# A change to a kernel

A Trainium2 kernel in raw Bass. Each change is traced through the code before it is run; then its result is given, and at the end why.

## The inputs

From the reference program:

~~~python
D_MODEL = 1024
BATCH = 1
SEQ = 256
DEPTH = 1
HEAD_DIM = 64
N_SWA_HEADS = 8
N_SWA_KV = 2
WINDOW = 128
BLOCK = 128
N_DSA_HEADS = 4
N_IDX_HEADS = 4
IDX_DIM = 64
TOPK_MAX = 256
N_MEM_HEADS = 4
MEM_LEN = 256
N_BRANCH = 3
D_FF = 4 * D_MODEL
ROPE_THETA = 10000.0
EPS = 1e-6
SWA_WIDTH = N_SWA_HEADS * HEAD_DIM
SWA_KV_WIDTH = N_SWA_KV * HEAD_DIM
DSA_WIDTH = N_DSA_HEADS * HEAD_DIM
MEM_WIDTH = N_MEM_HEADS * HEAD_DIM
IN_SPLITS = (SWA_WIDTH, SWA_KV_WIDTH, SWA_KV_WIDTH,
             DSA_WIDTH, HEAD_DIM, HEAD_DIM,
             N_IDX_HEADS * IDX_DIM, IDX_DIM, N_IDX_HEADS,
             MEM_WIDTH, N_BRANCH * D_MODEL)
D_IN = sum(IN_SPLITS)
DEPTH_2 = 2
N_A_LAYERS = DEPTH_2 // 2
N_B_LAYERS = DEPTH_2 - N_A_LAYERS
DN_ALPHA = (2.0 * DEPTH_2) ** 0.25
DN_BETA = (8.0 * DEPTH_2) ** -0.25
LN_EPS = 1e-5
FFN_DIM = int(math.ceil(8 * D_MODEL / 3 / 256)) * 256
SGU_HIDDEN = 4 * D_MODEL
SGU_HALF = SGU_HIDDEN // 2
SGU_GROUPS = 8
SGU_CHUNK = 128
N_HEADS = 16
def setup_inputs(seed=0):
    out = dict(first_inputs(seed))
    for name, value in second_inputs(seed + 1).items():
        if name != "x":
            out[name + "_2"] = value
    return out
def setup_inputs(seed=0):
    import zlib
    import numpy as np
    out = dict(_drawn_inputs(seed))
    spreads = {}
    factors = {'g_mix': 3.291,
     'b_gate': 8.0,
     'sinks': 23.624,
     'g_mem': 8.0,
     'g_mlp': 3.131,
     'g_final': 2.758,
     'rel_table_2': 4.062,
     'sgu_ln_g_2': 8.0,
     'sgu_ln_b_2': 51.02,
     'sgu_b_s_2': 4.737,
     'cmp_b1_2': 22.891}
    for name, (base, spread) in spreads.items():
        noise = np.random.default_rng([zlib.crc32(name.encode()), seed]).standard_normal(out[name].shape)
        drawn = base * np.exp(spread * noise) if base else spread * noise
        out[name] = jnp.asarray(drawn.astype(out[name].dtype))
    for name, factor in factors.items():
        out[name] = (out[name] * factor).astype(out[name].dtype)
    return out
~~~

## The kernel

This version passes the check below. Parts that the changes do not touch are left out, as marked.

~~~python
from contextlib import ExitStack
import numpy as np
import concourse.bass as bass
from concourse import mybir
F32 = mybir.dt.float32
I32 = mybir.dt.int32
BF16 = mybir.dt.bfloat16
F32R = mybir.dt.float32r
ACT = mybir.ActivationFunctionType
ALU = mybir.AluOpType
AX = mybir.AxisListType
P = 128
S = 256
NB = S // P
D = 1024
KT = D // P
# ... lines 17 to 25 left out
BODY = 6
# ... lines 27 to 46 left out
NH, NG = 16, 4
# ... lines 48 to 51 left out
MLP_BODY, FFN_BODY = 3, 2
# ... lines 53 to 57 left out
def plan_units():
# ... lines 59 to 74 left out
    u += [("kv", i) for i in KV_ORDER]
    u += ffn(2)
    u += [("qg", 0)] + [("q", i) for i in range(4)] + [("wo", i) for i in range(4)]
    u += ffn(3)
    return u
N_PAIR = NH // 2
# ... lines 81 to 91 left out
def plan_tiles():
# ... lines 93 to 95 left out
    def half_norm(n, b):
        return [("n", n, b, h) for h in range(2)]
# ... lines 98 to 100 left out
    def mix(steps):
        out = []
        for s in steps:
            if s[0] == "G":
                out += [("g", 2 * s[1] + s[2])]
            elif s[0] == "T":
                out += [("T", s[1], p) for p in range(4)]
        return out
    names += half_norm(0, 0) + [("vec",)] + half_norm(0, 1)
# ... lines 110 to 112 left out
    names += [("g", 0)] + [("turn", i) for i in range(-(-N_TURN // 2))] + [("g", 1)]
# ... lines 114 to 116 left out
    names += [("m", 0), ("hm", 0), ("m", 1), ("hm", 1), ("rel",)] + [("m", c) for c in range(2, MLP_CHUNKS)]
    names += norm(3) + ffn(0) + [("wst", i) for i in range(2)]
    names += half_norm(4, 0) + [("sv", 0, 0)] + half_norm(4, 1) + [("sv", 1, 0), ("sv", 0, 1), ("sv", 1, 1)]
    names += [("sv", i, b) for i in range(2, 8) for b in range(NB)]
    names += [("su", i) for i in range(16)] + [("mix", i) for i in range(16)]
    names += norm(5) + ffn(1)
    names += half_norm(6, 0) + [("kv", 3, 0)] + half_norm(6, 1) + [("kv", 5, 0), ("kv", 3, 1), ("kv", 5, 1)]
    names += [("kT", s, f) for s in (0, 1, 2, 4) for f in range(2)]
# ... lines 125 to 134 stand in the diff
        if i == 2:
            names += [("ct", 1)]
    names += norm(8) + ffn(3) + norm(9)
    held, out, turn = [0] * 8, {}, 0
    for seq, name in enumerate(names):
        if name[0] == "m":
            bank = name[1] % MLP_BODY
# ... lines 142 to 153 stand in the diff
        elif name[0] == "ov" and name[1] < N_PAIR - 3:
            bank = 7
        else:
            bank, turn = turn % 4, turn + 1
        out[name] = (bank, held[bank], seq)
        held[bank] += 1
    return out
# ... lines 161 to 167 left out
SECOND = {("w3", 0, 0), ("sv", 1), ("w3", 1, 0), ("kv", 5), ("q", 0), ("w3", 3, 0)}
BY_POOL = SECOND | {("pdm", 1)}
def plan_split_slots():
    slots, turn = [], 0
    for name in ORDER:
# ... lines 173 to 176 left out
        else:
            slots.append(turn % SPLIT)
            turn += 1
# ... lines 180 to 183 left out
def by_token(name):
    if name[0] in ("w1", "w3"):
        return name[1] in TOK and name[2] == 0
    return name[0] in ("proj", "sv") or name in (("mu", 0), ("mu", 1), ("kv", KV_ORDER[0]), ("kv", KV_ORDER[1]))
# ... lines 188 to 200 left out
def width(name):
    return KT * (3 * NH if name == ("qg", 0) else UC)
# ... lines 203 to 205 left out
TILES = plan_tiles()
# ... lines 207 to 218 left out
for _s in MIX1:
# ... lines 220 to 222 left out
    elif _s[0] == "S":
# ... lines 224 to 229 left out
def two_blocks(nc, t, out):
    ctx = ExitStack()
    with ctx:
# ... lines 233 to 241 left out
        banks = [ctx.enter_context(nc.psum_tensor(f"bank{i}", [P, 512], F32)) for i in range(8)]
# ... lines 243 to 289 left out
        cmax = sb("cmax", [P, NH])
        csum = sb("csum", [P, NH])
        crcp = sb("crcp", [P, NH])
# ... lines 293 to 298 left out
        def take(at, *shape, of=None):
            n = int(np.prod(shape))
            a = (arena if of is None else of)[:, at[0]:at[0] + n]
            at[0] += n
            if len(shape) == 1:
                return a
            names = "abcd"[:len(shape)]
            return a.rearrange("p (%s) -> p %s" % (" ".join(names), " ".join(names)),
                               **{x: s for x, s in zip(names[:-1], shape[:-1])})
# ... lines 308 to 311 left out
        at = [0]
        memt = take(at, NB, D, of=shared_rows)
        vec_rows = take(at, D, of=shared_rows)[0:N_VEC]
        pe_rows = take(at, P, of=shared_rows)[0:32]
        b1_rows = take(at, P, of=shared_rows)[0:4]
        roped = take([0], NB, R_COLS, of=shared_rows)
        rel = [xn_flat.rearrange("p (h s) -> p h s", s=S), take([0], NH // 2, S, of=shared_rows)]
        at = [NH // 2 * S]
        pc = take(at, NB, NH, 32, of=shared_rows)
        pcT = take(at, NG, S, of=shared_rows)
        at = [2 * KT * S]
        rel_rows = take(at, NH)[0:33]
        onehot = take(at, N_REL)[0:33]
        rel_out = take(at, N_REL)
        rel_wide = take(at, P)[0:33]
        at = [2 * KT * S]
        proj = take(at, NB, C_GATE)
        qkT = take(at, N_TURN, S)
        rope_tmp = qkT[:].rearrange("p a s -> p (a s)")[:, 0:4 * NB * 10 * 32].rearrange(
            "p (x b h e) -> p x b h e", x=4, b=NB, h=10)
        gate_rest = take(at, 6, S)
        kmT = take(at, 2, S)
        vm = take(at, NB, S)
        isc = take(at, NB, S)
        maskD = take(at, NB, S)
# ... lines 337 to 340 left out
        at = [0]
        uT = take(at, 16, S)
        vtok = take(at, NB, SGU)
        ws = vtok[:, 0, 0:GROUPS * P].rearrange("p (g s) -> p g s", g=GROUPS)
        wsT = take(at, GROUPS, P)
        sgu_g = take(at, SGU)
        sgu_b = take(at, SGU)
        bs_bc = take(at, GROUPS * P)
        at = [0]
        qT = take(at, 8, S)
        prob_late = take(at, 8, S)
        k_cmp = take(at, 2, 2, 2, S)
        k_att = take(at, 2, 2, 2, S)
        vv = take(at, 2 * NB, NG, HD)
        cx_all = take(at, 2 * 16 * NG * 16)
        cx = cx_all.rearrange("p (s j g i) -> p s j g i", s=2, j=16, g=NG)
        prob = [cx_all.rearrange("p (k s) -> p k s", k=8), k_cmp.rearrange("p a b c s -> p (a b c) s"), prob_late,
                xn_flat.rearrange("p (k s) -> p k s", k=8)]
        hidc = take(at, 2, 2, NG, 32)
        kcT = take(at, NG, 2, 16)
        cmp_w = [a.rearrange("p a s -> p (a s)").rearrange("p (k c) -> p k c", k=KT) for a in (qT, prob_late)]
        vc = take(at, NG, 4 * HD)
# ... lines 363 to 369 stand in the diff
        mask_causal = const[:, K_CAUSAL:K_CAUSAL + S]
        freq = const[:, K_FREQ:K_FREQ + 32]
        row_valid = const[:, K_ROW:K_ROW + 1]
        arrived = [sem(f"arrived{i}") for i in range(SLOTS)]
        half_done = sem("half_done")
        unit_used = sem("unit_used")
        hi_ready = sem("hi_ready")
        split_ready = sem("split_ready")
        hT_rounded, hT_ready = sem("hT_rounded"), sem("hT_ready")
        tile_done = sem("tile_done")
# ... lines 380 to 416 left out
        def tile_ready(eng, name):
            eng.wait_ge(tile_done, TILES[name][2] + 1)
            return bank_of(name)
        def tile_copied(eng, name):
            eng.wait_ge(tile_read[TILES[name][0]], TILES[name][1] + 1)
        def frees(name):
            return tile_read[TILES[name][0]]
# ... lines 424 to 431 left out
        def parts(name, k):
            return [r.rearrange("p (k c) -> p k c", k=k) for r in halves(SPLITS[name], width(name))]
        def chained(eng, step):
            count = [0]
            def link(ins):
                ins.then_inc(step, 1)
                count[0] += 1
                eng.wait_ge(step, count[0])
# ... lines 440 to 442 left out
        def attention(n):
            tiles = []
            if n < 2:
                for h in range(8):
                    kv, j = h // 4, h % 4
                    part = slice(64 * kv, 64 * kv + 64)
                    w = P * (n + 1)
                    tiles.append((qkT[part, T_QS + j, n * P:(n + 1) * P], qkT[part, T_KS, 0:w], w,
                                  mask_swa[:, S - w:S], 0.125, sinks[:, h:h + 1],
                                  [proj[:, k, C_VS + kv * HD:C_VS + (kv + 1) * HD] for k in range(n + 1)],
# ... lines 453 to 487 left out
        def _(sp):
# ... lines 489 to 557 left out
            def second_cmp():
                sp.wait_ge(cmp_used, 1)
                load_cmp(1, 0)
                sp.wait_ge(tile_done, TILES[("cr", 0)][2] + 1)
# ... lines 562 to 617 left out
        def _(pe):
# ... lines 619 to 622 left out
            def settle(ins):
                if owed[0]:
                    ins.then_inc(unit_used, owed[0])
                    owed[0] = 0
            def open_tile(name):
                b, held, _ = TILES[name]
                if held:
                    pe.wait_ge(tile_read[b], held)
                return banks[b]
            def have(name):
                if name in SPLITS:
                    pe.wait_ge(split_ready, AHEAD + SPLITS[name] + 1)
                else:
                    u = UNITS[name]
                    pe.wait_ge(arrived[u % SLOTS], arrival(u))
            def turn(o, a, n=P):
                return pe.transpose(o, a, ident[0:n, 0:n])
            def passes(k, last):
                return ((0, 0, k == 0, False), (0, 1, False, False), (1, 0, False, k == last))
            def up_T_split(o, unit, c0, n, norm=None, act=both_hT):
                for k in range(KT):
                    if norm is not None:
                        normed(norm, NB - 1, k)
                    for w, a, start, stop in passes(k, KT - 1):
                        ins = mm(o, unit[w][:, k, c0:c0 + n], act[a][:, k, :], start, stop)
                        if start:
                            settle(ins)
                return ins
            def up_tok_split(o, unit, n, b, norm=None, act=both_hT, turns=None, hidden=None):
                for k in range(KT):
                    if norm is not None:
                        normed(norm, b, k)
                    if turns is not None and k in (4, 6):
                        turn_rows(turns, 1, (k - 4) // 2)
                    if hidden is not None and k == 6:
                        hidden(0)
                    for w, a, start, stop in passes(k, KT - 1):
                        ins = mm(o, act[a][:, k, b * P:(b + 1) * P], unit[w][:, k, 0:n], start, stop)
                        if start:
                            settle(ins)
                return ins
# ... lines 664 to 681 left out
            def down_last(before, last, n):
                units = [before]
                def add(u, b, h, ks=range(2)):
# ... lines 685 to 694 left out
                add(1, 0, 0).then_inc(half_done, 1)
                add(1, 0, 1).then_inc(half_done, 1)
                add(0, 1, 0)
                add(1, 1, 0).then_inc(half_done, 1)
                add(0, 1, 1).then_inc(unit_used, 1)
# ... lines 700 to 758 left out
            turn(o[:, V_PE:V_PE + 32], pe_rows, 32).then_inc(tile_done, 1)
            norm(0, 1)
            keep_warm(WARM_FIRST)
            for i in range(N_PROJ):
                have(("proj", i))
                for b in range(NB):
                    o = open_tile(("p", i, b))
                    up_tok_split(o[:, 0:UC], parts(("proj", i), KT), UC, b, None if i else 0).then_inc(tile_done, 1)
# ... lines 767 to 771 left out
            for f in range(2):
                o = open_tile(("mk", f))
                up_T_split(o[:, 0:S], parts(("memkv", 0), KT), f * P, P, None if f else 1, both_two).then_inc(tile_done, 1)
            owed[0] += 1
            have(("memkv", 1))
            for b in range(NB):
                o = open_tile(("mv", b))
                up_tok_split(o[:, 0:S], parts(("memkv", 1), KT), S, b, None, both_two).then_inc(tile_done, 1)
            owed[0] += 1
            def gate(i, f):
                have(("gate", i))
                o = open_tile(("g", 2 * i + f))
                up_T_split(o[:, 0:S], parts(("gate", i), KT), f * P, P).then_inc(tile_done, 1)
# ... lines 785 to 788 left out
                o = open_tile(("turn", i))
# ... lines 790 to 798 left out
                tile_copied(pe, ("turn", i))
# ... lines 800 to 972 left out
            def ffn(f, between=None):
# ... lines 974 to 977 left out
                def up_w3(tiles, w3):
                    for ft in range(2):
                        up_T_split(tiles[ft][:, S:2 * S], w3, ft * P, P).then_inc(tile_done, 1)
# ... lines 981 to 992 left out
                def first_by_tokens(n):
# ... lines 994 to 997 left out
                    up_tok_split(o[:, S:2 * S], parts(("w3", f, 0), KT), UC, 0, turns=n).then_inc(tile_done, 1)
# ... lines 999 to 1001 left out
                    up_tok_split(o[:, S:2 * S], parts(("w3", f, 0), KT), UC, 1).then_inc(tile_done, 1)
# ... lines 1003 to 1072 left out
            def first_two(units, tiles, n):
                for j in range(2):
                    have(units[j])
                    o = open_tile(tiles[j][0])
                    up_tok_split(o[:, 0:S], parts(units[j], KT), S, 0, None if j else n,
                                 turns=n if j else None).then_inc(tile_done, 1)
                for j in range(2):
                    o = open_tile(tiles[j][1])
                    up_tok_split(o[:, 0:S], parts(units[j], KT), S, 1, None if j else n).then_inc(tile_done, 1)
# ... lines 1082 to 1088 left out
            for i in range(2, 8):
                have(("sv", i))
                for b in range(NB):
                    o = open_tile(("sv", i, b))
                    up_tok_split(o[:, 0:S], parts(("sv", i), KT), S, b).then_inc(tile_done, 1)
                owed[0] += 1
            for i in range(8):
                have(("su", i))
                for f in range(2):
                    o = open_tile(("su", 2 * i + f))
                    up_T_split(o[:, 0:S], parts(("su", i), KT), f * P, P).then_inc(tile_done, 1)
                owed[0] += 1
            tile_copied(pe, ("wst", 0))
            tile_copied(pe, ("wst", 1))
            pe.wait_ge(v_ready, NB)
            def mix(ft):
                g = ft // 2
                o = open_tile(("mix", ft))
                for b in range(NB):
                    ins = mm(o[:, b * P:(b + 1) * P], vtok[:, b, ft * P:(ft + 1) * P], wsT[:, g, :], True, True)
                    settle(ins)
# ... lines 1110 to 1113 left out
            def gated_unit(i):
                have(("so", i))
                pe.wait_ge(hid_ready, MLP_CHUNKS + FFN_CHUNKS + i + 1)
                return parts(("so", i), 2), hidden_chunk(i % MLP_BODY)
# ... lines 1118 to 1123 left out
            first_two([("kv", s) for s in (3, 5)], [[("kv", s, b) for b in range(NB)] for s in (3, 5)], 6)
            for s in KV_ORDER[2:]:
                have(("kv", s))
                tiles = [open_tile(("kT", s, f)) for f in range(2)]
                for f in range(2):
                    up_T_split(tiles[f][:, 0:S], parts(("kv", s), KT), f * P, P).then_inc(tile_done, 1)
                owed[0] += 1
            def compress(s):
                o = open_tile(("cr", s))
                pe.wait_ge(cx_ready, s + 1)
                for h in range(2):
                    pe.wait_ge(cmp_in[h], 16 * (s + 1))
                    for j in range(8):
# ... lines 1137 to 1139 left out
                        if j < 7:
                            settle(ins)
                    ins.then_inc(tile_done if h else cmp_used, 1)
            def turn_compressed(s):
                tile_copied(pe, ("cr", s))
                for m in range(2):
                    o = open_tile(("ch", s, m))
# ... lines 1147 to 1158 left out
            for m in range(2):
                tile_copied(pe, ("ch", 0, m))
            o = open_tile(("ck",))
            for half in range(2):
                for m in range(2):
                    ins = mm(o[half * 64:half * 64 + 64, 0:P], cw2[:, 0, m, :],
                             hidc[:, 0, m].rearrange("p g i -> p (g i)"), m == 0, m == 1)
                    settle(ins)
            ins.then_inc(tile_done, 1)
            for m in range(2):
                tile_copied(pe, ("ch", 1, m))
            o = open_tile(("cv",))
            for r in range(4):
                for g in range(NG):
                    for m in range(2):
# ... lines 1174 to 1196 stand in the diff
                for br in range(2):
                    for hh in range(2):
                        p = 2 * b + hh
                        h, g, _, part, w = pair_tile(i, p)
                        if br == 0 and 4 * i + p >= 3:
                            pe.wait_ge(score_taken, 4 * i + p - 2)
                        ins = mm(pair_bank(i, p)[:, br * S:br * S + w], qT[part, i, b * P:(b + 1) * P],
                                 keys(2 + br, h % 2 != g % 2)[part, g // 2, 0:w], True, True)
                        if br == 0:
                            settle(ins)
                        else:
                            ins.then_inc(scored, 1)
            def compressed_scores(c):
                for i in range(4 * c, 4 * c + 4):
                    tile_copied(pe, ("q", i))
                o = open_tile(("cs", c))
                for b in range(NB):
                    for i in range(4):
                        ins = mm(o[:, b * P + i * 32:b * P + (i + 1) * 32], qT[:, 4 * c + i, b * P:(b + 1) * P],
                                 kcT[:, (4 * c + i) // 2].rearrange("p f i -> p (f i)"), True, True)
                        settle(ins)
                ins.then_inc(tile_done, 1)
            def compressed_probs(c):
                o = open_tile(("ct", c))
                pe.wait_ge(pc_ready, c + 1)
                for g in range(2):
                    for b in range(NB):
                        ins = turn(o[:, (g * NB + b) * P:(g * NB + b + 1) * P],
                                   pc[:, b, 8 * c + 4 * g:8 * c + 4 * g + 4, :].rearrange("p h i -> p (h i)"))
                        settle(ins)
                ins.then_inc(tile_done, 1)
            def pair_probs(i):
                for p in range(4):
                    o = open_tile(("pt", i, p))
                    pe.wait_ge(probs_ready, 4 * i + p + 1)
                    for br in range(2):
                        for k in range(p // 2 + 1):
                            ins = turn(o[:, (br * 2 + k) * P:(br * 2 + k + 1) * P],
                                       prob[pair_place(i)][:, 2 * p + br, k * P:(k + 1) * P])
                            settle(ins)
                    ins.then_inc(tile_done, 1)
            def pair_values(i):
                tile_copied(pe, ("ct", i // 4))
                for p in range(4):
                    tile_copied(pe, ("pt", i, p))
                o = open_tile(("ov", i))
                g = i // 2
                heads = [o[64 * hh:64 * hh + 64, 0:S] for hh in range(2)]
                for hh in range(2):
                    r = (2 * i + hh) % 4
                    settle(mm(heads[hh], vc[:, g, r * HD:(r + 1) * HD], pcT[:, g, :], True, False))
# ... lines 1248 to 1251 left out
                    for hh in range(2):
                        ins = mm(heads[hh], vv[:, br * NB, g, :], probT[:, hh:4:2, br, 0, :], False, br == 1)
                ins.then_inc(tile_done, 1)
            def wo(i):
                have(("wo", i))
                pe.wait_ge(attended_ready, 2 * i + 2)
                return parts(("wo", i), 2), features(i)
# ... lines 1259 to 1272 stand in the diff
            compressed_scores(0)
            queries(5)
            pair_probs(0)
            queries(6)
            compressed_probs(0)
            for b in range(NB):
                pair_scores(2, b)
# ... lines 1280 to 1294 left out
            tile_copied(pe, ("ov", N_PAIR - 4))
# ... lines 1296 to 1308 left out
        def _(act):
# ... lines 1310 to 1319 left out
            def round_unit(name, i=None, offset=0):
# ... lines 1321 to 1328 left out
                elif name == ("so", 7):
# ... lines 1330 to 1339 left out
            def gain(n, b, h):
# ... lines 1341 to 1343 left out
                o = tile_ready(act, name)
                for k in range(4):
# ... lines 1346 to 1348 left out
                    ins = act.activation(hT_tmp[:, kt, b * P:(b + 1) * P], o[:, k * P:(k + 1) * P], ACT.Identity,
                                         bias=bias, scale=g)
                ins.then_inc(frees(name), 1)
            def round_half(n, b, h):
                hi = both_two[0] if n == 1 else hT_hi
                tile_copied(act, ("n", n, b, h))
# ... lines 1355 to 1369 left out
            def round_turned(n, b):
                for h in range(2):
                    o = tile_ready(act, ("n", n, b, h))
# ... lines 1373 to 1384 left out
            def copy_tile(name, dst, cols=S, scale=None):
# ... lines 1386 to 1390 left out
                ins.then_inc(frees(name), 1)
# ... lines 1392 to 1419 left out
            def gate(i, f):
# ... lines 1421 to 1423 left out
                act.activation(gate_tile(f), o[:, 0:S], ACT.Tanh, scale=0.5,
                               bias=colv[:, row:row + 1]).then_inc(frees(("g", f)), 1)
# ... lines 1426 to 1428 left out
                copy_tile(("turn", i), qkT[:, 2 * i:2 * i + n, :].rearrange("p a s -> p (a s)"), n * S)
# ... lines 1430 to 1440 left out
            def copy_probs(n):
                tiles = attention(n)
                for p in range(4):
# ... lines 1444 to 1449 left out
                    act.activation(dst, src, ACT.Copy).then_inc(frees(("T", n, p)), 1)
# ... lines 1451 to 1468 left out
            for ft in range(KT):
                act.wait_ge(merged_raw, ft + 1)
                act.activation(hT_hi[:, ft, :], gate_tile(ft), ACT.Copy, scale=0.5).then_inc(merged_rounded, 1)
# ... lines 1472 to 1479 left out
            def mlp():
# ... lines 1481 to 1483 left out
                def relu(c):
                    bank, _, seq = TILES[("m", c)]
# ... lines 1486 to 1511 left out
            def ffn(f, following, between=None):
                first = ("w1", f, 1)
                def silu(c, ft):
                    bank, _, seq = TILES[("f", f, c, ft)]
                    activate(bank, seq + 1, ACT.Silu, S)
                def silu_in_turn(k, ft, i):
                    bank, _, seq = TILES[("f", f, FFN_BODY + k, ft)]
# ... lines 1519 to 1567 left out
            def gelu_v(i, b):
                o = tile_ready(act, ("sv", i, b))
                act.activation(vtok[:, b, i * UC:(i + 1) * UC], o[:, 0:S], ACT.Gelu).then_inc(frees(("sv", i, b)), 1)
# ... lines 1571 to 1580 left out
            for i in range(8):
                for f in range(2):
                    o = tile_ready(act, ("su", 2 * i + f))
                    act.activation(uT[:, 2 * i + f, :], o[:, 0:S], ACT.Gelu).then_inc(frees(("su", 2 * i + f)), 1)
# ... lines 1585 to 1595 left out
            ffn(1, (("kv", 3), ("kv", 5)))
            def copy_values(s, b):
                o = tile_ready(act, ("kv", s, b))
                act.activation(vv[:, (s - 3) // 2 * NB + b, :, 0:HD], o[:, 0:S].rearrange("p (g d) -> p g d", g=NG),
                               ACT.Copy).then_inc(frees(("kv", s, b)), 1)
            norm(6, ("kv", 0), lambda: copy_values(3, 0))
            copy_values(5, 0)
            copy_values(3, 1)
            round_unit(("kv", 1))
            copy_values(5, 1)
            round_unit(("kv", 2))
            key_slot = {0: 0, 1: 1, 2: 2, 4: 3}
            for s in KV_ORDER[2:]:
                for f in range(2):
                    copy_tile(("kT", s, f), keys(key_slot[s], 0)[:, f, :])
                tile_copied(act, ("kT", s, 1))
# ... lines 1612 to 1614 left out
                if s == 0:
                    round_unit(("kv", 4))
# ... lines 1617 to 1619 left out
            def compressed(s):
                for m in range(2):
                    o = tile_ready(act, ("ch", s, m))
                    act.activation(hidc[:, s, m, :, 0:N_CMP], o[:, 0:HD].rearrange("p (g i) -> p g i", g=NG)[:, :, 0:N_CMP],
                                   ACT.Gelu, bias=colv[:, V_B1 + 2 * s + m:V_B1 + 2 * s + m + 1]).then_inc(
                                       frees(("ch", s, m)), 1)
            def copy_raw(s):
                o = tile_ready(act, ("cr", s))
                act.activation(hid_tok[:, s, :], o[:, 0:S], ACT.Copy).then_inc(frees(("cr", s)), 1)
# ... lines 1629 to 1635 left out
            ffn(2, (("qg", 0), ("q", 0)), compression)
            def copy_compressed():
                o = tile_ready(act, ("ck",))
                for half in range(2):
                    part = slice(64 * half, 64 * half + 64)
                    ins = act.activation(kcT[part, :, half, :],
                                         o[part, 0:P].rearrange("p (g i) -> p g i", g=NG)[:, :, 0:16], ACT.Copy)
                ins.then_inc(frees(("ck",)), 1)
            norm(7, ("q", 1), copy_compressed)
            o = tile_ready(act, ("cv",))
            for r in range(4):
                part = slice(32 * r, 32 * r + 32)
                ins = act.activation(vc[part, :, r * HD:(r + 1) * HD], o[part, 0:S].rearrange("p (g d) -> p g d", g=NG),
# ... lines 1649 to 1655 stand in the diff
                m = i % PROBS
                for p in pairs:
                    act.wait_ge(score_taken, 4 * i + p + 1)
                    for k in (2 * p, 2 * p + 1):
                        s = prob[pair_place(i)][:, k, 0:P * (p // 2 + 1)]
                        ins = act.activation(s, s, ACT.Exp, bias=neg_max[:, m, k:k + 1], scale=-1.0,
                                             accum_out=row_sum[:, m, k:k + 1])
                if p == 3:
                    ins.then_inc(exps_ready, 1)
            def pair_probs(i):
                for p in range(4):
                    o = tile_ready(act, ("pt", i, p))
                    w = P * (p // 2 + 1)
                    act.activation(probT[:, p].rearrange("p a k q -> p a (k q)")[:, :, 0:w],
                                   o[:, :].rearrange("p (a s) -> p a s", a=2)[:, :, 0:w],
                                   ACT.Copy).then_inc(frees(("pt", i, p)), 1)
# ... lines 1672 to 1675 left out
            def compressed_probs(c):
                o = tile_ready(act, ("ct", c))
                act.activation(pcT[:, 2 * c:2 * c + 2, :].rearrange("p g q -> p (g q)"), o[:, :],
                               ACT.Copy).then_inc(frees(("ct", c)), 1)
            def round_attended(i):
                if i == 0:
                    act.wait_ge(unit_used, UNITS[("q", 3)] + 1)
                o = tile_ready(act, ("ov", i))
# ... lines 1684 to 1703 left out
            for i in range(1, N_PAIR):
# ... lines 1705 to 1708 left out
                elif i + 2 < N_PAIR:
# ... lines 1710 to 1727 left out
        def _(dve):
            link = chained(dve, dve_step)
            dve.sem_inc(split_ready, AHEAD)
            def angles():
# ... lines 1732 to 1734 left out
                for b in range(NB):
                    ins = dve.tensor_scalar(ang[:, 0, b, :], freq, pos_f[:, b:b + 1], None, ALU.mult)
                link(ins)
                magic = 1.5 * 2.0 ** 23
                link(dve.tensor_scalar(ang[:, 1], ang[:, 0], 1.0 / (2 * np.pi), magic, ALU.mult, ALU.add))
                link(dve.tensor_scalar(ang[:, 1], ang[:, 1], magic, None, ALU.subtract))
                rest = 2 * np.pi
                for k in range(4):
                    part = float(np.round(rest * 2.0 ** (5 + 8 * k)) / 2.0 ** (5 + 8 * k)) if k < 3 else float(np.float32(rest))
                    rest -= part
                    link(dve.scalar_tensor_tensor(out=ang[:, 0], in0=ang[:, 1], scalar=-part, in1=ang[:, 0],
                                                  op0=ALU.mult, op1=ALU.add))
                pi = float(np.nextafter(np.float32(np.pi), np.float32(0)))
                link(dve.tensor_scalar(ang[:, 2], ang[:, 0], pi, -pi, ALU.min, ALU.max))
                link(dve.scalar_tensor_tensor(out=ang[:, 1], in0=ang[:, 2], scalar=-1.0, in1=ang[:, 2],
                                              op0=ALU.mult, op1=ALU.max))
                dve.tensor_scalar(ang[:, 3], ang[:, 1], -1.0, float(np.pi / 2), ALU.mult, ALU.add).then_inc(angle_ready, 1)
# ... lines 1752 to 1761 left out
            def norm_rows(n):
# ... lines 1763 to 1765 left out
                for b in range(NB):
# ... lines 1767 to 1772 left out
                    dve.scalar_tensor_tensor(out=msq[:, b:b + 1], in0=mv[:, b, 0:1], scalar=mv[:, b, 0:1],
                                             in1=mv[:, b, 1:2], op0=ALU.mult, op1=ALU.add).then_inc(var_ready, 1)
# ... lines 1775 to 1780 left out
                    dve.tensor_scalar(xn[:, b, :], src[:, b, :], rstd[:, b:b + 1], None, ALU.mult).then_inc(xn_ready, 2)
            def norm_turned(n):
                hi, lo = both_two if n == 1 else both_hT
                def gain(h):
# ... lines 1785 to 1790 left out
                    ins.then_inc(frees(name), 1)
# ... lines 1792 to 1815 left out
            def add(n, b, h):
# ... lines 1817 to 1847 left out
            def low_turned(n, b, h):
# ... lines 1849 to 1852 left out
                dve.tensor_tensor(hT_lo[place], o[:, :].rearrange("p (k s) -> p k s", k=4),
                                  hT_hi[place].bitcast(F32), ALU.subtract).then_inc(frees(name), 1)
# ... lines 1855 to 1871 left out
            dve.tensor_copy(colv[:], o[:, 0:N_COLV]).then_inc(frees(("vec",)), 1)
# ... lines 1873 to 1948 left out
            def maxima(n, half):
# ... lines 1950 to 1953 left out
                for p in both(n, half):
# ... lines 1955 to 1957 left out
                    for a in range(2):
                        k = 2 * p + a
                        _, _, w, addend, scale, first = tiles[k][:6]
# ... lines 1961 to 2031 left out
            for j in range(KT // 2):
                o = tile_ready(dve, ("mw", j))
                gated_branch(2 * j, o[:, 0:S])
                gated_branch(2 * j + 1, o[:, S:2 * S]).then_inc(frees(("mw", j)), 1)
# ... lines 2036 to 2038 left out
            for ft in range(KT):
# ... lines 2040 to 2043 left out
                dve.sem_inc(frees(("mg", ft)), 1)
# ... lines 2045 to 2061 left out
            def mlp():
                first = ("mu", 1)
                def hidden(c, i=None):
                    if i is None:
                        b, held, _ = TILES[("m", c)]
                        t0, t6, turn = 0, 0, 0
                    else:
                        b, held, _ = TILES[("m", MLP_BODY + c)]
                        t0, t6, turn, held = i * MLP_BODY, i * BODY, i, held - 1
# ... lines 2071 to 2073 left out
                    dve.tensor_tensor(hid[:, x, :], act_out[:, b, :], banks[b][:, :], ALU.mult).then_inc(tile_read[b], 1)
                    dve.wait_ge(tile_read[b], turn + (held + 1))
                    split_hidden(t0 + (c + 1 - 2), (hid[:, x, :], hid_hi[:, x], hid_lo[:, x])).then_inc(hid_ready, 1)
                def by_tokens(c):
                    name = ("m", c)
                    bank = TILES[name][0]
                    dve.wait_ge(act_ready, c + 1)
                    dve.tensor_tensor(hid[:, c, :], act_out[:, bank, :], banks[bank][:, :], ALU.mult).then_inc(frees(name), 1)
                def low_hidden(c):
                    o = tile_ready(dve, ("hm", c))
                    dve.wait_ge(ht_rounded, c + 1)
                    dve.tensor_tensor(hid_lo[:, c].rearrange("p f s -> p (f s)"), o[:, :],
                                      hid_hi[:, c].rearrange("p f s -> p (f s)").bitcast(F32),
                                      ALU.subtract).then_inc(frees(("hm", c)), 1)
# ... lines 2088 to 2093 left out
                dve.tensor_copy(rel_wide.rearrange("p (h r) -> p h r", h=NH),
                                rel_rows.unsqueeze(2).to_broadcast([33, NH, P // NH])).then_inc(rel_wide_ready, 1)
# ... lines 2096 to 2101 left out
                dve.tensor_copy(rel_out, o[:, 0:N_REL]).then_inc(frees(("rel",)), 1)
# ... lines 2103 to 2117 left out
            def ffn(f, following):
# ... lines 2119 to 2121 left out
                def by_tokens(b):
                    bank = TILES[("f", f, 0, b)][0]
                    dve.wait_ge(act_ready, base + b + 1)
                    dve.scalar_tensor_tensor(out=hid_tok[:, b, :], in0=act_out[:, bank, 0:S], scalar=0.5,
                                             in1=banks[bank][:, S:2 * S], op0=ALU.mult,
                                             op1=ALU.mult).then_inc(tile_read[bank], 1)
                def low_hidden():
                    o = tile_ready(dve, ("ht", f))
                    dve.wait_ge(ht_rounded, 2 + sorted(TOK).index(f) + 1)
                    dve.tensor_tensor(hid_lo[:, 0].rearrange("p f s -> p (f s)"), o[:, :],
                                      hid_hi[:, 0].rearrange("p f s -> p (f s)").bitcast(F32),
                                      ALU.subtract).then_inc(frees(("ht", f)), 1)
                    tile_copied(dve, ("ht", f))
                    dve.sem_inc(hid_ready, 1)
                def hidden(c, ft, i=None):
                    if i is None:
                        b, held, _ = TILES[("f", f, c, ft)]
                        t4, t6, turn = 0, 0, 0
                    else:
                        b, held, _ = TILES[("f", f, FFN_BODY + c, ft)]
                        t4, t6, turn, held = i * 2 * FFN_BODY, i * BODY, i, held - 1
# ... lines 2143 to 2147 left out
                    dve.scalar_tensor_tensor(out=raw, in0=act_out[:, b, 0:S], scalar=0.5, in1=banks[b][:, S:2 * S],
                                             op0=ALU.mult, op1=ALU.mult).then_inc(tile_read[b], 1)
                    dve.wait_ge(tile_read[b], turn + (held + 1))
# ... lines 2151 to 2205 left out
            for b in range(NB):
# ... lines 2207 to 2215 left out
                dve.tensor_tensor(vtok[:, b, :], vtok[:, b, :], sgu_b, ALU.add).then_inc(v_ready, 1)
            low_unit(rest_units.pop(0))
            def gated(i):
                if i >= MLP_BODY:
                    dve.wait_ge(unit_used, UNITS[("so", i - MLP_BODY)] + 1)
                for ft in (2 * i, 2 * i + 1):
# ... lines 2222 to 2225 left out
                    dve.tensor_tensor(raw.rearrange("p (b s) -> p b s", s=P), o[:, 0:S].rearrange("p (b s) -> p b s", s=P),
                                      bias, ALU.add).then_inc(frees(("mix", ft)), 1)
# ... lines 2228 to 2242 left out
            ffn(1, ("kv", 3))
            norm(6)
            low_unit(("kv", 0))
            low_unit(("kv", 1))
            low_unit(("kv", 2))
            low_unit(("kv", 4))
            dve.wait_ge(fills, 4)
            for s in range(2):
                tile_copied(dve, ("kT", s, 1))
                dve.wait_ge(k_swapped[s], 32)
                for g in range(NG):
                    for odd in range(2):
# ... lines 2255 to 2258 left out
                        for half in range(2):
                            ins = dve.tensor_tensor(cx[part, s, 8 * half:8 * half + 8, g, 0:N_CMP],
                                                    rows[:, :, half:half + N_CMP], pe_col[:, 8 * half:8 * half + 8, :],
                                                    ALU.add)
# ... lines 2263 to 2266 left out
            ffn(2, ("qg", 0))
            norm(7)
            def pair_maxima(i, b):
# ... lines 2270 to 2272 left out
                for p in (2 * b, 2 * b + 1):
                    h, _, _, _, w = pair_tile(i, p)
                    dve.wait_ge(scored, 4 * i + p + 1)
                    for br in range(2):
                        k = 2 * p + br
                        ins = dve.tensor_tensor_reduce(prob[pair_place(i)][:, k, 0:w], pair_bank(i, p)[:, br * S:br * S + w],
                                                       rel[h // 8][:, h % 8, S - w:S], -1.0, -GONE, ALU.add, ALU.min,
                                                       neg_max[:, m, k:k + 1])
                    ins.then_inc(score_taken, 1)
            def compressed_maxima(c):
                o = tile_ready(dve, ("cs", c))
                for b in range(NB):
                    w = CMP_KEYS[b]
                    first = (P if b == 0 else 0) + 31
                    ins = dve.tensor_tensor(sc[:, c, b, :, 0:w],
                                            o[:, b * P:(b + 1) * P].rearrange("p (h i) -> p h i", i=16)[:, :, 0:w],
                                            rel[c][:, :, first:first + 16 * (w - 1) + 1:16], ALU.add)
                ins.then_inc(frees(("cs", c)), 1)
                tile_copied(dve, ("cs", c))
                v = sc[:, c].rearrange("p b h i -> p (b h) i")[:, :, 0:N_CMP]
                link(dve.tensor_reduce(cmax[:], v, AX.X, ALU.max))
                dve.tensor_tensor(v, v, cmax[:].unsqueeze(2).to_broadcast([P, NH, N_CMP]),
                                  ALU.subtract).then_inc(cscore_ready, 1)
            def compressed_weights(c):
                dve.wait_ge(cexp_ready, c + 1)
                v = sc[:, c].rearrange("p b h i -> p (b h) i")[:, :, 0:N_CMP]
                link(dve.tensor_reduce(csum[:], v, AX.X, ALU.add))
                link(dve.reciprocal(crcp[:], csum[:]))
                gates = nsa_g.rearrange("p b (h r) -> p b h r", r=3)[:, :, 8 * c:8 * c + 8, 0]
                r = crcp[:].rearrange("p (b h) -> p b h", b=NB)
                link(dve.tensor_tensor(r, r, gates, ALU.mult))
                link(dve.tensor_scalar(r[:, 0], r[:, 0], row_valid, None, ALU.mult))
                for b in range(NB):
                    ins = dve.tensor_tensor(pc[:, b, 8 * c:8 * c + 8, 0:N_CMP], sc[:, c, b, :, 0:N_CMP],
                                            r[:, b].unsqueeze(2).to_broadcast([P, 8, N_CMP]), ALU.mult)
                ins.then_inc(pc_ready, 1)
            def pair_normalize(i):
# ... lines 2310 to 2313 left out
                g = nsa_g[:, :, 6 * i:6 * i + 6].rearrange("p b (h r) -> p b h r", h=2)[:, :, :, 1:3]
                link(dve.tensor_tensor(r, r, g, ALU.mult))
                for k in range(8):
                    s = prob[pair_place(i)][:, k, 0:P * (k // 4 + 1)]
                    ins = dve.tensor_scalar(s, s, row_rcp[:, m, k:k + 1], None, ALU.mult)
                    if k % 2:
                        ins.then_inc(probs_ready, 1)
            def low_attended(i):
                dve.wait_ge(attended_rounded, i + 1)
                o = tile_ready(dve, ("ov", i))
                dve.tensor_tensor(hT_lo[:, i, :], o[:, 0:S], hT_hi[:, i, :].bitcast(F32),
                                  ALU.subtract).then_inc(frees(("ov", i)), 1)
                tile_copied(dve, ("ov", i))
                dve.sem_inc(attended_ready, 1)
            low_unit(("q", 1))
            low_unit(("q", 2))
            dve.wait_ge(rel_back[0], 16)
            dve.wait_ge(unit_used, UNITS[("w2", 2, FFN_CHUNKS - 1)] + 1)
# ... lines 2332 to 2341 stand in the diff
            pair_normalize(0)
            compressed_maxima(0)
            compressed_weights(0)
            pair_normalize(1)
            for b in range(NB):
                pair_maxima(2, b)
            low_unit(("wo", 0))
            pair_maxima(3, 0)
# ... lines 2350 to 2378 left out
        def _(pool):
# ... lines 2380 to 2406 left out
            for ft in range(KT):
                pool.wait_ge(gated_parts, ft + 1)
                link(pool.tensor_tensor(gate_tile(ft), gate_tile(ft), gate_tile(8 + ft), ALU.add))
                pool.tensor_tensor(gate_tile(ft), gate_tile(ft), gate_tile(16 + ft), ALU.add).then_inc(merged_raw, 1)
# ... lines 2411 to 2416 left out
            tile_copied(pool, ("rel",))
            copies = NH // REL_PARTS
            rows = rel_dram.ap().rearrange("h (r i) n -> (h r) i n", r=P // NH)
# ... lines 2420 to 2430 left out
            pool.dma_start(rel[0], bass.AP(rel_dram, P - 1, [[N_REL - 1, P], [P * N_REL, NH // 2], [1, S]])
# ... lines 2432 to 2459 left out
            pool.dma_start(rel[1], bass.AP(rel_dram, P - 1 + NH // 2 * P * N_REL,
                                           [[N_REL - 1, P], [P * N_REL, NH // 2], [1, S]])).then_inc(rel_back[1], 16)
# ... lines 2462 to 2501 left out
~~~

## The check

Each version is built for the chip and then run in the instruction-level simulator with its race detector on. The run must end, and the outputs must be finite and agree with the reference within bounds. A version can fail by a data race, a semaphore race, a deadlock, NaN or inf, wrong values, a read of memory that it has not written, or a refusal by the build. The simulator fills memory that was never written with NaN and refuses most reads of bytes that still belong to an earlier tile.

## Change 1, to the kernel above

~~~diff
--- before.py
+++ after.py
@@ -125,10 +125,10 @@
     third = ffn(2)
     names += [("cr", 0)] + [("ch", 0, m) for m in range(2)] + third[0:2]
     names += [("cr", 1)] + [("ch", 1, m) for m in range(2)] + third[2:]
-    names += half_norm(7, 0) + [("ck",), ("cv",)] + half_norm(7, 1)
+    names += half_norm(7, 0) + [("ck",), ("cv",)] + half_norm(7, 1) + [("qg",)]
     def probs(i):
         return [("pt", i, p) for p in range(4)]
-    names += [("qg",)] + [("q", i) for i in range(4)] + [("qt",), ("q", 4), ("cs", 0), ("q", 5)] + probs(0)
+    names += [("q", i) for i in range(4)] + [("q", 4), ("cs", 0), ("q", 5)] + probs(0)
     names += [("q", 6), ("ct", 0), ("ov", 0), ("q", 7), ("cs", 1)]
     for i in range(1, N_PAIR):
         names += probs(i) + [("ov", i)]
@@ -142,12 +142,12 @@
         elif name[0:2] == ("n", 2):
             bank = 2 + name[3]
         elif name[0] == "hm":
-            bank = 3 - name[1]
+            bank = 0 if name[1] else 3
         elif name[0] == "rel":
             bank = 3
         elif name[0] == "vec":
             bank = 5
-        elif name == ("cr", 1):
+        elif name in (("cr", 1), ("qg",)):
             bank = 4
         elif name[0:2] == ("ch", 1):
             bank = 5 + name[2]
@@ -363,7 +363,6 @@
         sc = take(at, 2, NB, 8, 16)
         cw2 = take(at, 2, 2, HD)
         nsa_g = take(at, NB, 3 * NH)
-        nsa_gT = take(at, S)[0:3 * NH, :]
         rel_dram = nc.dram_tensor("rel_scratch", (NH, P, N_REL), F32, kind="Internal")
         ident = const[:, K_ID:K_ID + P]
         mask_swa = const[:, K_SWA:K_SWA + S]
@@ -1174,23 +1173,17 @@
                         ins = mm(o[32 * r:32 * r + 32, g * HD:(g + 1) * HD], hidc[:, 1, m, g, :], cw2[:, 1, m, :],
                                  m == 0, m == 1)
             ins.then_inc(tile_done, 1)
+            have(("qg", 0))
+            gates = open_tile(("qg",))
+            up_tok_split(gates[:, 0:3 * NH], parts(("qg", 0), KT), 3 * NH, 0, 7)
             rest_of_norm(7)
-            have(("qg", 0))
-            o = open_tile(("qg",))
-            up_T_split(o[0:3 * NH, 0:S], parts(("qg", 0), KT), 0, 3 * NH, 7).then_inc(tile_done, 1)
+            up_tok_split(gates[:, 3 * NH:6 * NH], parts(("qg", 0), KT), 3 * NH, 1, 7).then_inc(tile_done, 1)
             owed[0] += 1
             def queries(i):
                 have(("q", i // 2))
                 o = open_tile(("q", i))
                 up_T_split(o[:, 0:S], parts(("q", i // 2), KT), i % 2 * P, P).then_inc(tile_done, 1)
                 owed[0] += i % 2
-            def gate_rows():
-                tile_copied(pe, ("qg",))
-                o = open_tile(("qt",))
-                for b in range(NB):
-                    ins = turn(o[:, b * 3 * NH:(b + 1) * 3 * NH], nsa_gT[:, b * P:(b + 1) * P], 3 * NH)
-                    settle(ins)
-                ins.then_inc(tile_done, 1)
             def pair_scores(i, b):
                 if b == 0:
                     tile_copied(pe, ("q", i))
@@ -1259,14 +1252,13 @@
             queries(0)
             queries(1)
             queries(2)
-            for name in (("kT", 2, 1), ("kT", 4, 1), ("kv", 5, 1), ("ck",), ("cv",)):
+            for name in (("kT", 2, 1), ("kT", 4, 1), ("kv", 5, 1), ("ck",), ("cv",), ("qg",)):
                 tile_copied(pe, name)
             for k in (2, 3):
                 pe.wait_ge(k_swapped[k], 32)
             for b in range(NB):
                 pair_scores(0, b)
             queries(3)
-            gate_rows()
             queries(4)
             for b in range(NB):
                 pair_scores(1, b)
@@ -1649,7 +1641,8 @@
                                      ACT.Copy)
             ins.then_inc(frees(("cv",)), 1)
             o = tile_ready(act, ("qg",))
-            act.activation(nsa_gT, o[0:3 * NH, 0:S], ACT.Tanh, scale=0.5).then_inc(frees(("qg",)), 1)
+            act.activation(nsa_g.rearrange("p b c -> p (b c)"), o[:, 0:NB * 3 * NH], ACT.Tanh,
+                           scale=0.5).then_inc(frees(("qg",)), 1)
             def queries(i):
                 copy_tile(("q", i), qT[:, i, :], scale=HD ** -0.5)
             def pair_exps(i, pairs=range(4)):
@@ -2332,10 +2325,8 @@
             for b in range(NB):
                 pair_maxima(0, b)
             low_unit(("q", 3))
-            o = tile_ready(dve, ("qt",))
-            dve.tensor_scalar(nsa_g.rearrange("p b c -> p (b c)"), o[:, 0:NB * 3 * NH], 1.0, 0.5,
-                              ALU.add, ALU.mult).then_inc(frees(("qt",)), 1)
-            tile_copied(dve, ("qt",))
+            tile_copied(dve, ("qg",))
+            link(dve.tensor_scalar(nsa_g, nsa_g, 1.0, 0.5, ALU.add, ALU.mult))
             dve.wait_ge(fills, 5)
             for b in range(NB):
                 pair_maxima(1, b)
~~~

### Trace

1. The diff in order.
 - `plan_tiles`: `("qg",)` stays right after `half_norm(7, 1)`, and `("qt",)` goes.
 - `("hm", 1)` moves from bank 2 to bank 0, and `("qg",)` moves to bank 4, out of the `turn` rotation.
 - `nsa_gT` is dropped.
 - PE: `qg` is computed by tokens in two halves, columns 0:48 before `rest_of_norm(7)` and 48:96 after. `gate_rows` goes. `tile_copied` of `("qg",)` joins the list before `pair_scores(0)`.
 - ACT: Tanh writes `nsa_g` directly, 96 columns.
 - DVE: waits for `qg` and scales `nsa_g` in place under `link`.

2. Does the `tile_done` order still match the names? `tile_ready` waits for `TILES[name][2] + 1` on one counter, so PE must increment in list order. The list gives ck, cv, n(7,1,0), n(7,1,1), qg, q0..q3, q4, cs0, q5. PE runs cv, then the first gate half with no increment, then `rest_of_norm(7)`, then the second half with `.then_inc(tile_done, 1)`, then queries 0, 1, 2, 3, 4, cs0, q5. One increment fewer (`gate_rows`) goes with one name fewer. The order matches.

3. `("hm", 1)` in bank 0. Bank sequence: m0→0, hm0→3, m1→1, hm1→0, rel→3, m2→2, m3→0. With X earlier tiles in bank 0, m0 has held X, hm1 X+1 and m3 X+2. `open_tile(("hm",1))` would wait for X+1 reads. That read is `by_tokens(0)` on DVE, which increments `frees(("m",0))` after taking ACT's output through `act_ready`, so both readers are past. `low_hidden(1)` increments `tile_read[0]` to X+2.

4. Does the mlp loop count survive the extra tile in bank 0? `hidden(c, i)` takes `TILES[("m", MLP_BODY + c)]` with `held - 1`. For c=0, i=1 it waits for 1 + (X+2-1+1) = X+3, the value after m3 is read: X (earlier tiles), m0, hm1, m3. For i=2 it is X+4. The formula starts from m3, after hm1, so it absorbs the change. Banks 1 and 2 give m4 and m5 the same way; bank 2 has one tile fewer before both m2 and m5. PE's own loop wait is left out; the printed DVE side is derived from the table.

5. Bank 4 for `qg`: who used it last? The table has `("cr", 1)`, so `open_tile` waits for its copy. The running sums of `ffn(2)` are also outside the table. Could PE write while DVE still reads such a sum? The first matmul stands behind `normed(7, 0, k)` in `up_tok_split`, and norm 7 of block 0 needs block 0's residual with both halves added. If bank 4 holds a block 0 sum, as the order in `down_last` (b 0 first) suggests, its reader is done. The bank map of the sums is left out.

6. Two accumulation groups share bank 4. The first group, columns 0:48, ends with its stop on k=7 before the second group's start. The Trainium skill's page on PSUM says a start clears the written bits of the bank and quadrants and keeps data. A finished group therefore keeps its 48 columns, and the second one overwrites 48:96 and accumulates there. Both groups are in sequence on PE. All 96 columns on 128 partitions are written before the increment.

7. Does `have(("qg", 0))` before `rest_of_norm(7)` lock up? PE now needs the unit's split and block 0 of hT before it turns block 1. DVE has `ffn(2, ("qg", 0))` and ACT has `ffn(2, (("qg", 0), ("q", 0)), compression)`, both before their norm 7. Block 0's hT needs only n(7,0,h), already issued before ck. `first_two` for norm 6 has this shape: `have(kv 3)`, block 0 with `norm=n`, and only then the turns; there ACT and DVE are called as `ffn(1, ...kv 3...)`, `norm(6)`. For `have` and the block 0 half the waits have the same shape, so no cycle appears from them.

8. Does `by_token`, which lacks `qg`, change the layout? Its use is left out. `("memkv", 1)` is read by `up_tok_split` and is not in that list either, so `parts(..., KT)` serves both roles. Width is 8·48 and the slice 0:3*NH is 0:48. In bounds.

9. Rotation. Let n(7,0,0) take bank t mod 4. Now n70→t, t+1; ck→t+2; cv→t+3; n71→t, t+1; q0→t+2 (waits ck), q1→t+3 (waits cv), q2→t, q3→t+1, q4→t+2, cs0→t+3, q5→t, pt(0,0)→t+1 (waits q3), pt(0,1)→t+2 (q4), pt(0,2)→t+3 (cs0), pt(0,3)→t (q5). cs0 is read by `compressed_maxima(0)` on DVE, which stands after `pair_normalize(0)` and needs no probability tile. ACT reads cv, then qg, then the queries; none waits on a later PE tile. Later tiles keep their distance of four and only shift; `ffn(3)` takes bank and held from `TILES`, `act_out[:, b]` included.

10. Scores over the gate tile. `pair_scores` writes banks outside the rotation, bank 4 possibly among them. PE waits `tile_copied(pe, ("qg",))` first, which is tile_read[4] ≥ held+1, incremented by ACT's Tanh after it finishes. ACT reaches the Tanh after cv, which PE issued long before. Neither an overwrite nor a lock follows.

11. `nsa_g`: who writes first? ACT writes all 96 columns from PSUM, column b*48+c, the same order as the removed turns gave. Its arena bytes: 12928 up to `vc`, plus 512 and 256, put it at about 13696–13792, inside the old `bs_bc`, last read in the SGU before `ffn(1)`. ACT's Tanh follows norm 6 and norm 7 tiles that depend on those reads. `nsa_gT` beside it was written at the same point.

12. DVE: `tile_copied(dve, ("qg",))` orders the in-place scaling after ACT. `link` waits for its own completion before `pair_normalize` and `compressed_weights` read `nsa_g`; this matters because the Trainium skill's VectorE page warns that the pipeline flush does not make a same-engine read-after-write safe. (tanh(x/2)+1)·0.5 is unchanged in value. Only ACT increments tile_read[4] between, so that wait has one meaning.

13. Block 1's `normed(7, 1, k)` is still waited on all k in the second half, so `queries(0)` without a norm finds hT complete; block 0 was waited on in the first half.

14. Weighing: the riskiest new access is PE's write to bank 4 before block 1 is normalised. It is closed by `normed(7, 0, k)` together with `open_tile`, and on the other side by the added `tile_copied` of `("qg",)`. What remains open is unprinted: the sums' bank map and PE's mlp loop. The forecast is a pass.

Verdict before the run: it passes the check (chance of passing: 84 in 100).

### Result

The version passed the check. It also gave the right result on a Trainium2 chip.

## Why change 1 passed

A near version deadlocked:

~~~text
DeadlockException: Deadlock detected!
simulate(): machine quiescent with 36 timeline(s) still parked — deadlock:
  core 0 I-10534: parked on SemWait { wait: SyncWait { sync_type: semaphore, id: 109, ant_name: Some("tile_done"), wait_mode: sem_ge_imm, wait_value: Some(268), wait_reg: None }, receive_overhead_ns: 8 }
  core 0 I-12739: parked on SemWait { wait: SyncWait { sync_type: semaphore, id: 107, ant_name: Some("hT_rounded"), wait_mode: sem_ge_imm, wait_value: Some(32), wait_reg: None }, receive_overhead_ns: 11 }
[cut]
~~~

From that version to this one:

~~~diff
--- before.py
+++ after.py
@@ -126,5 +126,5 @@
     names += [("cr", 0)] + [("ch", 0, m) for m in range(2)] + third[0:2]
     names += [("cr", 1)] + [("ch", 1, m) for m in range(2)] + third[2:]
-    names += half_norm(7, 0) + [("ck",), ("cv",), ("qg",)] + half_norm(7, 1)
+    names += half_norm(7, 0) + [("ck",), ("cv",)] + half_norm(7, 1) + [("qg",)]
     def probs(i):
         return [("pt", i, p) for p in range(4)]
~~~

The riskiest point is the single counter `tile_done`. `tile_ready` waits for `TILES[name][2] + 1`, so PE must finish tiles in exactly the order of `names`. The change splits the gate tile around `rest_of_norm(7)`: the first `up_tok_split` has no increment, and only the second ends in `.then_inc(tile_done, 1)`. The tile therefore completes after both turns of block 1. `half_norm(7, 1) + [("qg",)]` numbers it there.

The near version placed `("qg",)` before `half_norm(7, 1)`. Let its number be s; the two turned tiles of block 1 then have s+1 and s+2, and their readers wait for s+2 and s+3. After both turns PE has raised the counter only to s+2. The reader of the second tile needs s+3, which only the second gate half can supply. That half calls `up_tok_split(..., 1, 7)` and needs the same tile normalised through `normed(7, 1, k)`, so the waits form a cycle.

The message fits: one timeline is parked on `tile_done` at 268 and one on `hT_rounded` at 32. These are likely a reader of the last turned tile and an instruction that needs it rounded; the message names neither, and its list is cut.

The deciding rule, that a counter carries no name and its numbering must follow issue order, comes from the code.

The trace in hindsight. The forecast was right. Step 2 decided it: it compared the list with PE's order and placed the one increment after `rest_of_norm(7)`, which is exactly what the near version had out of step. One unit is wrong: step 11 calls 12928 and 13696–13792 bytes, but `take` counts elements of the arena's rows. Its offsets and its placement inside the old `bs_bc` hold in elements. Step 4 left PE's own mlp loop open, step 5 the bank map of the running sums, step 7 part of the producers' waits, and step 8 the use of `by_token`; all rested on left-out lines. The pass settles in the simulator that none of these fails the check, and the chip run gave the right result. Step 7 found no cycle in the waits but did not say that the same PE code deadlocks under another numbering.

To carry over. When a tile's matmuls are split around other tiles and one counter announces all tiles in planned order, check that the tile's place in the plan matches its final increment, not its first matmul.
